# A change to a kernel

A Trainium2 kernel in raw Bass. Each change is traced through the code before it is run; then its result is given, and at the end why.

## The inputs

From the reference program:

~~~python
D_MODEL = 1024
BATCH = 1
SEQ = 256
DEPTH = 2
HEAD_DIM = 64
MOBA_HEADS = 8
SB_HEADS = 8
MOBA_WIDTH = MOBA_HEADS * HEAD_DIM
SB_WIDTH = SB_HEADS * HEAD_DIM
ATTN_IN = 3 * (MOBA_WIDTH + SB_WIDTH)
ATTN_OUT = MOBA_WIDTH + SB_WIDTH
MOBA_BLOCK = 256
MOBA_TOPK = 3
MOBA_Q_CHUNK = 32
SB_Q_BLOCK = 128
ROPE_THETA = 500000.0
ROPE_DIMS = HEAD_DIM // 4
GDN_HEADS = 8
GDN_HEAD_DIM = 128
GDN_WIDTH = GDN_HEADS * GDN_HEAD_DIM
GDN_IN = 4 * GDN_WIDTH + 2 * GDN_HEADS
GDN_CONV = 4
GDN_CHUNK = 64
FFN_HIDDEN = -(-8 * D_MODEL // (3 * 256)) * 256
N_EVEN = (DEPTH + 1) // 2
N_ODD = DEPTH // 2
EPS = 1e-6
CTX_LEN = 256
GRID_W = 64
D_FF = 2816
N_MOD = 9
D_MIX = 1024
F_GROUPS = 4
F_GROUP_DIM = 64
F_W = F_GROUPS * F_GROUP_DIM
CONV_HEADS = 4
CONV_HEAD_DIM = 64
CONV_W = CONV_HEADS * CONV_HEAD_DIM
CONV_K = 3
MLA_HEADS = 8
QK_NOPE = 64
QK_ROPE = 32
V_DIM = 64
Q_LORA = 384
KV_LORA = 256
MLA_OUT = MLA_HEADS * V_DIM
ROPE_BASE = 10000.0
AXIS_ROPE = QK_ROPE // 2
Q_BLOCK = 128
def setup_inputs(seed=0):
    out = dict(first_inputs(seed))
    for name, value in second_inputs(seed + 1).items():
        if name != "x":
            out[name + "_2"] = value
    return out
def setup_inputs(seed=0):
    import zlib
    import numpy as np
    out = dict(_drawn_inputs(seed))
    spreads = {}
    factors = {'norm_mix_g': 2.749,
     'gdn_norm_g': 4.95,
     'ctx_2': 3.817,
     'ffn1_norm_2': 8.0,
     'mix_norm_2': 5.676,
     'q_norm_2': 38.927,
     'kv_norm_2': 41.057,
     'ffn2_norm_2': 42.153,
     'final_norm_2': 8.129}
    for name, (base, spread) in spreads.items():
        noise = np.random.default_rng([zlib.crc32(name.encode()), seed]).standard_normal(out[name].shape)
        drawn = base * np.exp(spread * noise) if base else spread * noise
        out[name] = jnp.asarray(drawn.astype(out[name].dtype))
    for name, factor in factors.items():
        out[name] = (out[name] * factor).astype(out[name].dtype)
    return out
~~~

## The kernel

This version passes the check below. Parts that the changes do not touch are left out, as marked.

~~~python
from contextlib import ExitStack
import numpy as np
import concourse.bass as bass
from concourse import mybir
F32 = mybir.dt.float32
F32R = mybir.dt.float32r
I32 = mybir.dt.int32
ACT = mybir.ActivationFunctionType
ALU = mybir.AluOpType
AX_X = mybir.AxisListType.X
P = 128
D = 1024
KD = D // P
T = 256
NT = T // P
FFN = 2816
EPS = 1e-6
NEG = -1e30
HEADS = 8
DH = 64
SCALE = DH ** -0.5
GD = 128
MLA_QK = 96
# ... lines 24 to 31 left out
FIRST_UNITS = 4
FIRST = 4
HALF = 512
ADA_A, NORM_BANK = 4, 7
W = T + 2
EARLY = 3
# ... lines 38 to 43 stand in the diff
    dict(order=(8, 9, 10, 0, 1, 4, 6, 2, 5, 11, 12, 13, 7, 3), kv=9, kr=11, f=3, q_sums=6, kv_sums=12, q_rstd=7, kv_rstd=13,
         features=(7, 8), turn=12, rope=13, parts={8: (0, 2), 9: (2, 3)}, late=(3, 7)),
)
FFN_PARTS = ((0, 8), (8, 8), (16, 6))
def constants():
# ... lines 49 to 51 left out
    c["ident"] = (p == f) * 1.0
# ... lines 53 to 60 left out
    late = np.where(f <= p, 0.0, NEG)
# ... lines 62 to 66 left out
    swap = np.zeros((P, P))
# ... lines 68 to 101 left out
    at, cols = {}, []
    for name, a in c.items():
        at[name] = (sum(x.shape[1] for x in cols), a.shape[1])
# ... lines 105 to 114 left out
    at = {}
# ... lines 116 to 122 left out
    def __init__(self, kind, weight, kt, n, tokens, row0=0, offsets=None, stride=BODY * P, loads=None, **more):
        self.kind, self.weight, self.kt, self.n, self.tokens = kind, weight, kt, n, tokens
# ... lines 125 to 135 left out
    st = [("setup",), ("modulation", "first", 0, FIRST_UNITS)]
    def ffn(w_in, w_out, layer, tokens, norm, half=None, feeds=None, early=None):
# ... lines 138 to 159 left out
    for layer in range(2):
# ... lines 161 to 182 left out
WIDES = ((6, "attention", 6), (10, "attention", 7), (22, "delta", 7), (26, "delta", 7))
SECOND = 2 * 2 * MOD1
# ... lines 185 to 189 left out
    for unit0, count, first, last in HOSTS:
# ... lines 191 to 265 left out
def build(nc, dram, out, stages):
# ... lines 267 to 270 left out
    with ExitStack() as stack:
# ... lines 272 to 291 left out
        cond_wide = sb("cond_wide", [P, KD, 32])
        wide_rows = [nc.alloc_sbuf_tensor_at(name, [P, KD * 2 * W], F32, offset=int(h_at))
# ... lines 294 to 302 left out
        def at(name, kib, shape, dt=F32):
            offset = (base + 63) // 64 * 64 + int(kib * 1024)
            size = int(np.prod(shape[1:])) * 4
            assert offset + size <= limit, (name, offset + size - limit)
            return nc.alloc_sbuf_tensor_at(name, shape, dt, offset=offset)
# ... lines 308 to 312 left out
        normed = at("normed", 41.5, [P, 4, W])
        rstd_2 = at("rstd_2", 48, [P, 2, W])
        early_hi = at("early_hi", a_at, [P, KD, 2 * W], F32R)
        early_lo = at("early_lo", a_at + 16.125, [P, KD, 2 * W], F32R)
# ... lines 317 to 319 left out
        pos_i = at("pos_i", 56, [P, T], I32)
        ang = at("ang", 57, [P, 3, T])
        ada_first = at("ada_first", 22, [P, FIRST, FIRST_UNITS * HALF])
        y_out = at("y_out", 0, [P, 2, D])
# ... lines 324 to 335 stand in the diff
        qk_first = at("qk_first", 50.125, [P, 6, 2 * T])
        qk_last = at("qk_last", 36, [P, 2, 2 * T])
        inv_l = at("inv_l", 37, [P, 2, 4, P])
# ... lines 339 to 362 left out
        qh = at("qh", 0, [P, HEADS, 2 * T])
        kv = at("kv", 48, [P, HEADS, 2 * T])
        v_tok2 = at("v_tok2", 16, [P, 4, HEADS * DH])
        rot2 = at("rot2", 24, [P, 2, T])
# ... lines 367 to 369 left out
        ps = stack.enter_context(nc.psum_tensor("ps", [P, 8, 2 * T], F32))
        def rows_in(t, a, n):
            return t[:, a:a + KD * n].rearrange("p (k n) -> p k n", k=KD)
# ... lines 373 to 379 stand in the diff
        ident, ones = const("ident"), const("ones")
        s_in0 = sem("conditions_and_unit_matrices_loaded")
        s_in = sem("vectors_loaded")
# ... lines 383 to 400 left out
        s_wide = [sem(f"wide_rows_loaded_{k}") for k in range(2)]
# ... lines 402 to 419 left out
        def event(name):
            if name not in done:
                done[name] = sem(name)
            return done[name]
# ... lines 424 to 432 left out
        def link(eng, ins, who):
            steps[who][1] += 1
            ins.then_inc(steps[who][0], 1)
            eng.wait_ge(*steps[who])
# ... lines 437 to 447 left out
        def scaled_place(feeds, c):
# ... lines 449 to 452 left out
            return hi[:, :, c * W:c * W + W], lo[:, :, c * W:c * W + W]
        def blk(j, n=1):
            return proj[:, j * T:(j + n) * T]
        def wide_load(sp, n, k):
            i = KD * n + k
            if i >= 2:
                sp.wait_ge(event("modulation_rows_multiplied"), KD + i - 1)
# ... lines 460 to 467 stand in the diff
            pe.wait_ge(s_wide[i % 2], 32 * (i // 2 + 1))
# ... lines 469 to 476 stand in the diff
            act.wait_ge(event("modulation_rows_multiplied"), KD * (n + 2))
            nc.scalar.copy(ada_acc[:, 0], ps[:, WIDES[n][2], :]).then_inc(event("modulation_sums_copied"), 1)
        def wide_turned(pe, n):
            pe.wait_ge(event("modulation_sums_copied"), n + 2)
            for q in range(4):
                last = nc.tensor.transpose(ps[:, WIDES[n][2], q * P:(q + 1) * P], ada_acc[:, 0, q * P:(q + 1) * P], ident)
            last.then_inc(event("modulation_sums_turned"), 1)
        def wide_columns(dve, n):
            unit0, _, bank = WIDES[n]
            dve.wait_ge(event("modulation_sums_turned"), n + 2)
            turned = ps[:, bank, :].rearrange("p (q j r) -> p j q r", q=4, r=32)
            for j in range(0, 4, 2):
                u = unit0 + j
                for c in range(1 if u < SECOND else 2):
                    dst = mod1[:, 4 * u:4 * u + 8] if u < SECOND else mod2[:, c, 4 * (u - SECOND):4 * (u - SECOND) + 8]
                    last = nc.vector.tensor_copy(dst.rearrange("p (j q) -> p j q", q=4), turned[:, j:j + 2, :, 0 if u < SECOND else c + 1])
            last.then_inc(s_mod, 4)
        def rows_of(u):
# ... lines 495 to 520 stand in the diff
                    last = mm(bank[:, P:3 * P], q[r, P:T], k[r, :], start=True, stop=True)
                else:
                    mm(bank[:, 0:T], k[r, 0:P], q[r, :], start=True, stop=True)
                    last = mm(bank[:, T:3 * P], k[r, P:T], q[r, P:T], start=True, stop=True)
# ... lines 525 to 532 stand in the diff
                    for n in range(3):
                        last = tr(bank[:, n * P:(n + 1) * P], p[:, n * P:(n + 1) * P], ident)
                else:
                    mm(bank[:, 0:T], const("from"), p[:, 0:T], start=True, stop=False)
                    mm(bank[:, P:T], ones, p[:, T:3 * P], start=False, stop=True)
                    last = mm(bank[:, T:3 * P], const("from"), p[:, T:3 * P], start=True, stop=True)
                last.then_inc(event("middle"), 1)
            def values(u):
# ... lines 541 to 546 stand in the diff
                bank = ps[r, 4 + (u // 2) % 2, :]
                w = pt[:, u % 2]
                mm(bank[:, 0:T], v_tok[:, 0, u * DH:(u + 1) * DH], w[:, 0:T], start=True, stop=False)
# ... lines 550 to 578 stand in the diff
                                         accum_out=stat[:, u, 5:6]).then_inc(event("exps"), 1)
                else:
                    link(act, nc.scalar.activation(p, s, ACT.Abs), "act")
                    link(act, nc.scalar.activation(p, p, ACT.Exp, scale=-1.0), "act")
                    nc.scalar.activation(p, p, ACT.Ln, bias=1.0).then_inc(event("exps"), 1)
            def out_weights(u):
                if u < 8:
                    act.wait_ge(event("middle"), u + 1)
                    nc.scalar.copy(pt[:, u % 2], ps[:, 2 + u % 2, 0:3 * P]).then_inc(event("weights_out"), 1)
# ... lines 588 to 619 stand in the diff
                    link(dve, V.tensor_reduce(stat[:, u, 1:2], s[:, P:3 * P], AX_X, ALU.max), "dve")
                    V.tensor_scalar(stat[:, u, 2:4], stat[:, u, 0:2], -1.0, None, ALU.mult).then_inc(event("scores_scaled"), 1)
                else:
# ... lines 623 to 629 stand in the diff
                    V.tensor_scalar(p[:, P:3 * P], p[:, P:3 * P], stat[:, u, 7:8], None, ALU.mult).then_inc(event("probs"), 1)
                else:
                    link(dve, V.scalar_tensor_tensor(out=p, in0=s, scalar=0.0, in1=p, op0=ALU.max, op1=ALU.add), "dve")
                    V.tensor_tensor(p, p, const("valid"), ALU.mult).then_inc(event("probs"), 1)
            def log_weights(u):
# ... lines 635 to 665 stand in the diff
        def delta_tensor(pe, st):
            mm, tr = nc.tensor.matmul, nc.tensor.transpose
            pe.wait_ge(s_evac, tiles_before(st))
            pe.wait_ge(s_mod, units_before(st))
# ... lines 670 to 788 left out
        def delta_squares(pool, lin):
            for j in range(8):
# ... lines 791 to 793 left out
                nc.gpsimd.tensor_tensor(sq[:, j % 2], blk(2 * j, 2), blk(2 * j, 2), ALU.mult).then_inc(event("qk_squared"), 1)
# ... lines 795 to 895 left out
        def delta_vector(dve, st, split):
# ... lines 897 to 912 left out
            def prepared(gr, s):
                dve.wait_ge(event("decays"), gr + 1)
                bank = lambda n: ps[:, 4 * s + n, :].rearrange("p (m n) -> p m n", m=4)
# ... lines 916 to 922 left out
            def merged(G, level, s):
                if level == 0:
                    dve.wait_ge(event("merge_bx"), G * 14 + s + 1)
                    V.tensor_tensor(inv_x[:, s], spread(ident, 4), ps[:, s, :].rearrange("p (m n) -> p m n", m=4), ALU.subtract)
                    V.tensor_tensor(inv_y[:, s], spread(ident, 4), inv_m[:, s], ALU.subtract).then_inc(event("merged"), 1)
# ... lines 928 to 930 left out
                v, bank = (inv_x, 2 + s) if level < 6 else (inv_y, 4 + s)
                V.tensor_tensor(v[:, s], v[:, s], ps[:, bank, :].rearrange("p (m n) -> p m n", m=4), ALU.subtract).then_inc(event("merged"), 1)
# ... lines 933 to 963 left out
            def gated(gr, s):
# ... lines 965 to 968 left out
                V.tensor_tensor(o_sq[:, s], o_sq[:, s], blk(24 + 2 * gr, 2), ALU.mult).then_inc(event("delta_gated"), 1)
# ... lines 970 to 993 left out
        def delta_gpsimd(pool, st):
            for G in range(2):
                for level in range(7):
                    for s in range(2):
# ... lines 998 to 1001 left out
                        nc.gpsimd.tensor_tensor(inv_m[:, s], inv_l[:, s], spread(const(f"merge{level}"), 4), ALU.mult).then_inc(event("merge_masked"), 1)
# ... lines 1003 to 1008 left out
        def mixer_step_tensor(pe, lin, t):
# ... lines 1010 to 1028 left out
            if t == at_["turn"]:
                pe.wait_ge(s_evac, g0 + at_["kr"] + 1)
                pe.wait_ge(event("latent_rstd"), 2 * layer + 1)
                mm(ps[:, 7, 0:T], const("swap2"), proj2[:, 13, 0:T], start=True, stop=True).then_inc(event("k_rotated"), 1)
# ... lines 1033 to 1041 left out
        def fourier_tokens(pe, layer, i):
            mm = nc.tensor.matmul
            pe.wait_ge(event("fourier_copied"), 4 * layer + 2 * (2 - layer))
            for k in range(NT):
# ... lines 1046 to 1054 stand in the diff
        def mixer_step_scalar(act, lin, t):
            layer = lin.weight[1]
            at_, n_s, g0 = MIXER_STEPS[layer], 2 - layer, lin.g0 - lin.more["first"]
            if t in latent_squares(layer):
# ... lines 1059 to 1073 left out
            for n, width, r, bank, count in sums:
                nc.scalar.activation(r[:, 0:n], r[:, 0:n], ACT.Exp, scale=-0.5).then_inc(event("latent_rstd"), 1)
            if t - 1 in at_["features"]:
                i = at_["features"].index(t - 1)
                act.wait_ge(event("fourier_features"), 4 * layer + i + 1)
                nc.scalar.copy(fm[:, i], ps[:, 4 + i % 2, :].rearrange("p (t n) -> p t n", t=NT)).then_inc(event("fourier_copied"), 1)
            for k in range(*at_["parts"].get(t, (0, 0))):
                latent_hi(act, layer, k)
        def latent_hi(act, layer, k):
            _, dst, c = latent_parts(2 - layer)[k]
            n = 10 * layer + k
            act.wait_ge(event("latent_scaled"), n + 1)
            nc.scalar.copy(lat_hi[:, dst, cols(c)], tmp[:, n % 4]).then_inc(event("latent_hi"), 1)
# ... lines 1087 to 1092 stand in the diff
                nc.scalar.copy(hi[:, 2 + f, 0:n_s * T], cv[:, f, 0:n_s * T]).then_inc(event("conv_hi"), 1)
            conv_out(0)
            for i in range(2 * n_s):
                act.wait_ge(event("fourier_done"), 4 * layer + i + 1)
                nc.scalar.copy(hi[:, i % 2, cols(i // 2)], ps[:, 4 + i, 0:T]).then_inc(event("mixed_hi"), 1)
# ... lines 1098 to 1100 left out
        def latent_scaled(dve, layer, k):
            n_s = 2 - layer
            block_, dst, c = latent_parts(n_s)[k]
            q = dst < 3
            dve.wait_ge(event("latent_rstd"), 2 * layer + (1 if q else 2))
            g = vec_at["q_norm_2"] + 3 * layer + dst if q else vec_at["kv_norm_2"] + 2 * layer + dst - 3
            nc.vector.scalar_tensor_tensor(out=tmp[:, (10 * layer + k) % 4], in0=proj2[:, block_, cols(c)], scalar=vec[:, g:g + 1],
                                           in1=(ssq if q else rstd)[:, cols(c)], op0=ALU.mult, op1=ALU.mult).then_inc(event("latent_scaled"), 1)
        def latent_lo(dve, layer, k):
            _, dst, c = latent_parts(2 - layer)[k]
            n = 10 * layer + k
            dve.wait_ge(event("latent_hi"), n + 1)
            nc.vector.tensor_tensor(lat_lo[:, dst, cols(c)], tmp[:, n % 4], lat_hi[:, dst, cols(c)].bitcast(F32), ALU.subtract).then_inc(event("lat_written"), 1)
# ... lines 1114 to 1128 left out
        def mixer_step_vector(dve, lin, t):
# ... lines 1130 to 1133 left out
            if t == 2:
                dve.wait_ge(event("latents_squared"), 5 * layer + 2)
                V.tensor_tensor(ssq[:, 0:n], sq[:, 0, 0:n], sq[:, 1, 0:n], ALU.add).then_inc(event("latents_added"), 1)
            if t == 3:
                dve.wait_ge(event("latents_squared"), 5 * layer + 3)
                dve.wait_ge(event("latents_added"), 3 * layer + 1)
                V.tensor_tensor(ssq[:, 0:n], ssq[:, 0:n], sq[:, 0, 0:n], ALU.add).then_inc(event("latents_added"), 1)
            if t == at_["kv"] + 2:
                dve.wait_ge(event("latents_squared"), 5 * layer + 5)
                V.tensor_tensor(rstd[:], sq[:, 0, :], sq[:, 1, :], ALU.add).then_inc(event("latents_added"), 1)
# ... lines 1144 to 1149 left out
            if t == at_["rope"]:
                dve.wait_ge(event("k_rotated"), layer + 1)
                link(dve, V.tensor_tensor(tmp2[:], ps[:, 7, 0:T], const("sin2"), ALU.mult), "dve")
                link(dve, V.tensor_tensor(proj2[:, 13, 0:T], proj2[:, 13, 0:T], const("cos2"), ALU.mult), "dve")
                V.tensor_tensor(proj2[:, 13, 0:T], proj2[:, 13, 0:T], tmp2[:], ALU.add).then_inc(event("k_roped"), 1)
# ... lines 1155 to 1161 left out
                dve.wait_ge(s_evac, g0 + t)
                convolved_rows(dve, layer, 1)
        def mixer_vector(dve, st):
            V = nc.vector
# ... lines 1166 to 1172 stand in the diff
                return V.tensor_tensor(lo[:, 2 + f, 0:n_s * T], cv[:, f, 0:n_s * T], hi[:, 2 + f, 0:n_s * T].bitcast(F32), ALU.subtract)
            conv_lo(0)
            for i in range(2 * n_s):
                dve.wait_ge(event("mixed_hi"), 4 * layer + i + 1)
# ... lines 1177 to 1179 left out
        def mla_units(st):
            units = [(h, 0, 0, 2 * T) for h in range(HEADS)]
            return units + ([(h, T, T, T) for h in range(HEADS)] if st[1] == 0 else [])
        def mla_base(st):
            return 0 if st[1] == 0 else 16
        def rotate_query(pe, lin, h):
            L = lin.weight[1]
            pe.wait_ge(s_evac, lin.g0 + h + 1)
            if h == 0:
                pe.wait_ge(event("mixed_lo"), L + 1)
            if h >= 2:
                pe.wait_ge(event("q_roped"), 8 * L + h - 1)
            nc.tensor.matmul(ps[:, 6 + h % 2, 0:T], const("swap2")[0:MLA_QK], qh[0:MLA_QK, h, 0:T], start=True, stop=True).then_inc(event("q_rotated"), 1)
        def turn_values(pe, lin, h):
            L = lin.weight[1]
            pe.wait_ge(s_evac, lin.g0 + h + 1)
            if h >= 2:
                pe.wait_ge(event("v_tok2_written"), 8 * L + h - 1)
            for t in range(4):
                last = nc.tensor.transpose(ps[:, 4 + h % 2, t * P:(t + 1) * P], kv[:, h, t * P:(t + 1) * P], ident)
            last.then_inc(event("v2_turned"), 1)
        def values_taken(act, L, h):
            act.wait_ge(event("v2_turned"), 8 * L + h + 1)
# ... lines 1203 to 1224 stand in the diff
            units, b0, L = mla_units(st), mla_base(st), mixer_base(st)
            h, q0, k0, nk = units[i]
            if i < 2:
                pe.wait_ge(event("q_roped"), 8 * L + 8)
# ... lines 1229 to 1231 left out
            if i < HEADS:
                pe.wait_ge(event("keys_whole"), 8 * L + h + 1)
            for t in range(NT):
                last = nc.tensor.matmul(ps[:, score_bank(st, i, t), 0:nk], qh[0:MLA_QK, h, q0 + t * P:q0 + (t + 1) * P], kv[0:MLA_QK, h, k0:k0 + nk],
# ... lines 1236 to 1240 left out
        def mla_tensor(pe, st, tile):
            mm, tr = nc.tensor.matmul, nc.tensor.transpose
            units, b0, L = mla_units(st), mla_base(st), mixer_base(st)
# ... lines 1244 to 1248 left out
            def middle(i):
                _, _, _, nk = units[i]
                pe.wait_ge(event("mla_probs"), b0 + i + 1)
                if i == 0:
                    pe.wait_ge(event("v_tok2_written"), 8 * L + 8)
# ... lines 1254 to 1288 left out
        def mla_scalar(act, st):
            units, b0, L = mla_units(st), mla_base(st), mixer_base(st)
# ... lines 1291 to 1303 left out
            for i in range(1, n + 2):
                if i < n:
                    exps(i)
                if i >= 3 and i % 2:
                    b = (i - 3) // 2
                    act.wait_ge(event("mla_pair"), b0 // 2 + b + 1)
                    nc.scalar.copy(mixed_rows(st)[0][:, 4 + b % 4, cols(b // 4)], ps[:, 6 + b % 2, 0:T]).then_inc(event("mla_hi"), 1)
                if i < n + 1:
                    nk = units[i - 1][3]
                    act.wait_ge(event("mla_turned"), b0 + i)
                    nc.scalar.copy(pt2[:, (i - 1) % 3, 0:nk // P, 0:P], ps[:, 4, 0:nk].rearrange("p (k n) -> p k n", n=P)).then_inc(event("mla_copied_act"), 1)
# ... lines 1315 to 1352 left out
        def _(sp):
            head = const_at["upto"][0]
            sp.dma_start(consts[:, 0:head], dram["constants"][:, 0:head]).then_inc(s_in0, 16)
            def first_rows(k):
                if k >= FIRST:
                    sp.wait_ge(event("modulation_rows_multiplied"), k - FIRST + 1)
                src = dram["ada_w"][0][k * P:(k + 1) * P, 0:FIRST_UNITS * HALF]
                sp.dma_start(ada_first[:, k % FIRST], src).then_inc(s_first[k % FIRST], 16)
            def load_table(n):
                a, b = (head + (table.shape[1] - head) * (n + i) // 8 for i in range(2))
                sp.dma_start(consts[:, a:b], dram["constants"][:, a:b]).then_inc(s_rest, 16)
            def load_small():
                sp.dma_start(pos_i[:], dram["positions"].to_broadcast([P, T])).then_inc(s_pos, 16)
                sp.dma_start(heads_c[:, 0, :], dram["gdn_a_log"].to_broadcast([P, HEADS])).then_inc(s_rest, 16)
                sp.dma_start(heads_c[:, 1, :], dram["gdn_dt_bias"].to_broadcast([P, HEADS])).then_inc(s_rest, 16)
            def load(lin, j):
                g = lin.g0 + j
                slot = g % RING
                if g >= RING:
                    sp.wait_ge(s_lo, g - RING + 1)
                rows = w_rows(lin)
                dst = raw[:, slot, 0:lin.kt * P].rearrange("p (k n) -> p k n", k=lin.kt)
                for to, col, n in lin.pieces(j):
                    sp.dma_start(dst[:, :, to:to + n], rows[:, :, col:col + n]).then_inc(s_raw[slot], 16)
# ... lines 1377 to 1382 left out
            def unit_pair(unit, k):
# ... lines 1384 to 1386 left out
                if used > 0:
                    sp.wait_ge(s_ada_use, used)
                sp.dma_start(ada_raw[:, k % 2], w[:, 2 * k:2 * k + 2, col:col + HALF]).then_inc(s_ada_in[k % 2], 16)
# ... lines 1390 to 1395 left out
            for i, st in enumerate(stages):
# ... lines 1397 to 1400 left out
                elif st[0] == "modulation":
                    for k in range(2):
                        first_rows(k)
                    sp.dma_start(x_in[:], dram["x"][0].rearrange("(t p) d -> p t d", p=P)).then_inc(s_xin, 16)
                    sp.dma_start(ctx_in[:], dram["ctx_2"][0].rearrange("(t p) d -> p t d", p=P)).then_inc(s_xin, 16)
                    for k in range(2, KD):
                        first_rows(k)
                elif st[0] in ("attention", "delta"):
# ... lines 1409 to 1414 left out
                    for n, k in wides[2:]:
                        wide_load(sp, n, k)
            rows = out[0].rearrange("(t p) d -> p t d", p=P)
            for half in range(2):
                sp.wait_ge(s_outc, half + 1)
                sp.wait_ge(event("output_scaled_2"), half + 1)
                cut = slice(half * D // 2, (half + 1) * D // 2)
                sp.dma_start(rows[:, :, cut], y_out[:, :, cut]).then_inc(s_out, 16)
            sp.wait_ge(s_out, 32)
        @block.gpsimd
        def _(pool):
            for st in stages:
# ... lines 1427 to 1434 stand in the diff
                        pool.wait_ge(s_sq, k + 1)
                        if k:
                            pool.wait_ge(event("input_squares_added"), k)
                            last = nc.gpsimd.tensor_tensor(ssq[:], ssq[:], sq[:, k % 2, :], ALU.add)
# ... lines 1439 to 1446 left out
        def _(pe):
            mm, tr = nc.tensor.matmul, nc.tensor.transpose
            def tile(lin, j, h_waits, part=None):
# ... lines 1450 to 1454 left out
                src = lin.more.get("source", "h")
# ... lines 1456 to 1517 left out
            def waits(lin):
                src = lin.more.get("source", "h")
# ... lines 1520 to 1560 left out
            for st in stages:
                if isinstance(st, Linear):
                    linear(st)
                elif st[0] == "setup":
                    pe.wait_ge(s_in0, 16 * (1 + len(VECTOR_TILES[0])))
                    tr(ps[:, 0, 0:P], vec_in[:, 0, :], ident).then_inc(s_vecT, 1)
# ... lines 1567 to 1641 left out
        def _(act):
            A = nc.scalar.activation
            def split(lin, j):
# ... lines 1645 to 1649 left out
                nc.scalar.copy(w_hi[:, slot, 0:n], raw[:, slot, 0:n]).then_inc(s_hi, 1)
            def convolved(lin, j):
                act.wait_ge(event("conv_done"), j + 1)
                A(proj[:, j * T:(j + 1) * T], y_conv[:, j % 2], ACT.Silu).then_inc(s_silu, 1)
            def epilogue(lin, j):
# ... lines 1655 to 1657 left out
                if lin.kind == "swiglu":
# ... lines 1659 to 1671 left out
                    else:
# ... lines 1673 to 1679 left out
                        nc.scalar.copy(a_hi[:, j // 2, a0:a0 + n], a_f[:, (j // 2) % 2, 0:n]).then_inc(s_ahi, 1)
                elif lin.kind == "query":
                    act.wait_ge(s_evac, lin.g0)
                    act.wait_ge(event("conv_mixed"), 2 * lin.weight[1] + 2)
                    act.wait_ge(s_tile, g + 1)
                    nc.scalar.copy(qh[0:MLA_QK, j, 0:n], ps[0:MLA_QK, slot, 0:n]).then_inc(s_evac, 1)
                elif lin.kind == "project":
                    act.wait_ge(s_tile, g + 1)
                    nc.scalar.copy(proj[:, j * T:(j + 1) * T], ps[:, slot, 0:n]).then_inc(s_evac, 1)
# ... lines 1689 to 1711 left out
            for st in stages:
                if isinstance(st, Linear):
                    for j in range(st.n):
                        nxt = tile_of(st.g0 + j + AHEAD + 1)
                        if nxt and not held(st, nxt):
                            split(*nxt)
                        epilogue(st, j)
                        if st.kind in ("delta_in", "delta_gate", "delta_ab"):
# ... lines 1720 to 1728 stand in the diff
                        for m in late:
                            k, c = norm_parts(norm, st)[m]
                            i = norm[4]["subs"] + m
                            act.wait_ge(s_nt, i + 1)
                            A(h_hi[:, k, cols(c)], tmp[:, i % 4], ACT.Identity, bias=coef[:, c, 1, k:k + 1]).then_inc(s_nhi, 1)
                        if st.g0 + j == 20:
                            act.wait_ge(s_ang, 1)
                            A(rope[:, 1, :], ang[:, 0, :], ACT.Sin).then_inc(s_rope, 1)
                            A(rope[:, 0, :], ang[:, 1, :], ACT.Sin, scale=-1.0, bias=const("half_pi")).then_inc(s_rope, 1)
                elif st[0] == "setup":
                    act.wait_ge(s_zero, 1)
                    for t, rows in enumerate(VECTOR_TILES):
                        r = 0
                        for name, k in rows:
                            if name.startswith("b_mod_2"):
                                layer = 1 if name.endswith("'") else 0
                                src = dram["b_mod_2"][layer:layer + 1]
                            else:
                                src = dram[name]
# ... lines 1748 to 1758 left out
                    for k in range(KD):
                        act.wait_ge(s_xT, k + 1)
                        nc.scalar.copy(x[:, k, :], ps[:, X_BANKS[k % 4], :]).then_inc(s_xcopy, 1)
# ... lines 1762 to 1765 left out
                elif st[0] == "modulation":
# ... lines 1767 to 1771 left out
                    nc.scalar.copy(ada_acc[:, 0], ps[:, ADA_A, :]).then_inc(event("modulation_sums_copied"), 1)
# ... lines 1773 to 1826 left out
        def _(dve):
# ... lines 1828 to 1852 left out
            def ada_sum(unit):
                dve.wait_ge(s_ada_T, row_unit[unit] + 1)
                for c in range(1 if unit < SECOND else 2):
                    dst = mod1[:, 4 * unit:4 * unit + 4] if unit < SECOND else mod2[:, c, 4 * (unit - SECOND):4 * (unit - SECOND) + 4]
# ... lines 1857 to 1888 left out
            def epilogue(lin, j):
                g, slot = split_slot(lin, j)
                n = lin.tokens
                bank = ps[:, slot, 0:n]
# ... lines 1893 to 1916 left out
                if half is not None:
# ... lines 1918 to 1934 left out
                    if kind in ("delta_ab", "delta_gate"):
                        dve.wait_ge(s_evac, g + 1)
                        V.tensor_scalar(blk(32 if kind == "delta_ab" else 24 + j), z[:, 0:T], z[:, T:T + 1], None, ALU.add).then_inc(event("gate_blocks"), 1)
# ... lines 1938 to 1943 left out
                if kind == "swiglu":
# ... lines 1945 to 1947 left out
                    if j % 2:
                        dve.wait_ge(s_tile, g + 1)
                        dve.wait_ge(s_silu, lin.silu0 + pair + 1)
                        V.tensor_tensor(a_f[:, pair % 2, 0:n], silu_g[:, pair % 2, 0:n], bank, ALU.mult).then_inc(s_evac, 1 if lin.more["early"] and pair == 1 else 2)
# ... lines 1952 to 1965 left out
                elif kind == "mixer_in":
                    V.tensor_copy(proj2[:, mixer_block(lin, j), 0:n], bank).then_inc(s_evac, 1)
                elif kind == "key_value":
                    V.tensor_copy(kv[:, j, 0:n], bank).then_inc(s_evac, 1)
# ... lines 1970 to 2020 left out
            def norm_lo(norm, lin, m):
# ... lines 2022 to 2024 left out
                V.scalar_tensor_tensor(out=normed_rows(norm)[1][:, k, cols(c)], in0=tmp[:, i % 4], scalar=coef[:, c, 1, k:k + 1],
                                       in1=normed_rows(norm)[0][:, k, cols(c)].bitcast(F32), op0=ALU.add, op1=ALU.subtract).then_inc(s_h, 1)
# ... lines 2027 to 2044 left out
            for st in stages:
                if isinstance(st, Linear):
# ... lines 2047 to 2053 left out
                    for j in range(st.n):
# ... lines 2055 to 2059 left out
                        for unit, k in pairs_at.get(st.g0 + j, ()):
                            ada_rows(unit, k)
                        if st.g0 + j == 16:
                            angles()
                        if st.kind in ("delta_in", "delta_gate", "delta_ab"):
# ... lines 2065 to 2084 stand in the diff
                        norm, late = late_parts(st, j)
                        for m in late:
                            norm_part(norm, st, m)
                        for m in late:
# ... lines 2089 to 2160 left out
def kernel(**inputs):
# ... lines 2162 to 2166 left out
    dram = {name: nc.dram_tensor(f"in_{name}", list(a.shape), mybir.dt.from_np(a.dtype), kind="ExternalInput").ap()
# ... lines 2168 to 2172 left out
~~~

## The check

Each version is built for the chip and then run in the instruction-level simulator with its race detector on. The run must end, and the outputs must be finite and agree with the reference within bounds. A version can fail by a data race, a semaphore race, a deadlock, NaN or inf, wrong values, a read of memory that it has not written, or a refusal by the build. The simulator fills memory that was never written with NaN and refuses most reads of bytes that still belong to an earlier tile.

## Change 1, to the kernel above

~~~diff
--- before.py
+++ after.py
@@ -38,6 +38,8 @@
 HOST_MARGIN = 6
 LN_EXP = "natural_log_exp_and_others"
 SUMS_AFTER = 0
+ROPE_ORDER = (0, 4, 1, 5, 2, 6, 3, 7)
+WIDES_FIRST = 2
 MIXER_STEPS = (
     dict(order=(8, 9, 10, 11, 12, 13, 0, 1, 4, 6, 2, 5, 7, 3), kv=3, kr=5, f=6, q_sums=6, kv_sums=6, q_rstd=7, kv_rstd=7,
          features=(7, 8, 9, 10), turn=8, rope=9, parts={8: (0, 2), 9: (2, 4), 10: (4, 6), 11: (6, 8), 12: (8, 10)}),
@@ -324,12 +326,12 @@
         proj = at("proj", 0, [P, 33 * T])
         rope = at("rope", 60, [P, 2, T])
         v_tok = at("v_tok", 33, [P, NT, D])
-        sc = at("sc", 41, [P, 2, 3 * P])
-        scn = at("scn", 44, [P, 2, 3 * P])
-        pr = at("pr", 47, [P, 2, 3 * P])
-        pt = at("pt", 50, [P, 2, 3 * P])
-        rot = at("rot", 53, [P, 2, T])
-        stat = at("stat", 55, [P, 16, 8])
+        sc = at("sc", 41, [P, 3, 3 * P])
+        scn = at("scn", 45.5, [P, 2, 3 * P])
+        pr = at("pr", 48.5, [P, 3, 3 * P])
+        pt = at("pt", 53, [P, 2, 3 * P])
+        rot = at("rot", 56, [P, 2, T])
+        stat = at("stat", 58, [P, 16, 8])
         y_conv = at("y_conv", 33, [P, 2, T])
         gates = at("gates", 35, [P, 8, 2, HEADS])
         z_conv = at("z_conv", 45.75, [P, 2, T])
@@ -373,7 +375,7 @@
         h_hi, h_lo = (rows_in(t, 0, 2 * T) for t in h_rows)
         h_both = [rows_in(t, 0, 2 * W) for t in h_rows]
         h_one = [[rows_in(t, i * KD * W, W) for t in h_rows] for i in range(2)]
-        wide_one = [rows_in(t, KD * W, W) for t in wide_rows]
+        wide_one = [t[:, KD * W:KD * W + 4 * HALF] for t in wide_rows]
         def const(name, k=None):
             a, n = const_at[name]
             return consts[:, a:a + n] if k is None else consts[:, a + k * T:a + (k + 1) * T]
@@ -460,8 +462,7 @@
             for j in range(2):
                 name, layer, col = modulation_rows(WIDES[n][0] + 2 * j)
                 src = dram[name][layer][k * P:(k + 1) * P, col:col + 2 * HALF]
-                dst = wide_one[i % 2][:, KD // 2 * j:KD // 2 * (j + 1), 0:T]
-                sp.dma_start(dst, src.rearrange("p (a n) -> p a n", a=KD // 2)).then_inc(s_wide[i % 2], 16)
+                sp.dma_start(wide_one[i % 2][:, 2 * HALF * j:2 * HALF * (j + 1)], src).then_inc(s_wide[i % 2], 16)
         def wide_products(pe, n, k):
             i = KD * n + k
             bank = WIDES[n][2]
@@ -469,8 +470,8 @@
             if k == 0 and any(w[2] == bank for w in WIDES[:n]):
                 pe.wait_ge(s_mod, 4 + max(w[0] for w in WIDES[:n] if w[2] == bank))
             for j in range(4):
-                last = nc.tensor.matmul(ps[32 * j:32 * j + 32, bank, :].rearrange("p (a n) -> p a n", a=2), cond_wide[:, k, :],
-                                        wide_one[i % 2][:, 2 * j:2 * j + 2, 0:T], start=(k == 0), stop=(k == KD - 1))
+                last = nc.tensor.matmul(ps[32 * j:32 * j + 32, bank, :], cond_wide[:, k, :],
+                                        wide_one[i % 2][:, HALF * j:HALF * (j + 1)], start=(k == 0), stop=(k == KD - 1))
             last.then_inc(event("modulation_rows_multiplied"), 1)
         def wide_copied(act, n):
             act.wait_ge(s_mod, WIDES[n][0])
@@ -495,26 +496,31 @@
             r = (u % 2) * DH
             q = u // 2 if u < 8 else 12 + (u - 8) // 2
             return slice(r, r + DH), q, q + 4
+        def wide_end(n):
+            return KD * n + KD - 1 - WIDES_FIRST
         def attention_tensor(pe, st):
             mm, tr = nc.tensor.matmul, nc.tensor.transpose
+            wide_products(pe, 0, 0)
             pe.wait_ge(s_evac, tiles_before(st))
             pe.wait_ge(s_mod, units_before(st))
             pe.wait_ge(s_rope, 2)
-            for j in range(4):
-                mm(ps[:, j, :], const("swap"), blk(2 * j, 2), start=True, stop=True).then_inc(event("rotated"), 1)
-            for m in range(4):
+            for n, j in enumerate((0, 4, 2, 6)):
+                mm(ps[:, 2 + n, :], const("swap"), blk(j, 2), start=True, stop=True).then_inc(event("rotated"), 1)
+            def turn_token_values(m):
+                if m:
+                    pe.wait_ge(event("v_tok_written"), m)
                 for i in range(2):
                     v = (8 if m < 2 else 20) + 2 * (m % 2) + i
                     for t in range(NT):
-                        last = tr(ps[:, 4 + m, (2 * i + t) * P:(2 * i + t + 1) * P], proj[:, v * T + t * P:v * T + (t + 1) * P], ident)
+                        last = tr(ps[:, 7, (2 * i + t) * P:(2 * i + t + 1) * P], proj[:, v * T + t * P:v * T + (t + 1) * P], ident)
                 last.then_inc(event("values_turned"), 1)
             def scores(u):
                 r, q, k = rows_of(u)
                 q, k = blk(q), blk(k)
                 bank = ps[:, u % 2, :]
-                if u < 2:
-                    pe.wait_ge(event("roped"), 8)
-                else:
+                if u < 8:
+                    pe.wait_ge(event("roped"), 2 * (u // 2) + 2)
+                if u >= 2:
                     pe.wait_ge(event("scores_scaled"), u - 1)
                 if u < 8:
                     mm(bank[:, 0:P], q[r, 0:P], k[r, 0:P], start=True, stop=True)
@@ -525,8 +531,10 @@
                 last.then_inc(event("scores"), 1)
             def middle(u):
                 bank = ps[:, 2 + u % 2, :]
-                p = pr[:, u % 2]
+                p = pr[:, u % 3]
                 pe.wait_ge(event("probs"), u + 1)
+                if u < 2:
+                    pe.wait_ge(event("roped"), 4)
                 if u >= 2:
                     pe.wait_ge(event("weights_out"), u - 1)
                 if u < 8:
@@ -541,6 +549,7 @@
                 pe.wait_ge(event("weights_out"), u + 1)
                 if u == 0:
                     pe.wait_ge(event("v_tok_written"), 4)
+                    pe.wait_ge(event("roped"), 8)
                 if u % 2 == 0 and u >= 4:
                     pe.wait_ge(s_h, st[1] + u // 2 - 1)
                 r = slice((u % 2) * DH, (u % 2 + 1) * DH)
@@ -550,29 +559,35 @@
                 last = mm(bank[:, P:T], v_tok[:, 1, u * DH:(u + 1) * DH], w[:, T:3 * P], start=False, stop=True)
                 if u % 2:
                     last.then_inc(event("pair_attended"), 1)
+            turn_token_values(0)
+            wide_products(pe, 0, 1)
             scores(0)
-            for i in range(18):
+            for i in range(19):
+                if i >= 3:
+                    values(i - 3)
                 if i + 1 < 16:
                     scores(i + 1)
+                if 1 <= i < 4:
+                    turn_token_values(i)
                 if 1 <= i < 17:
                     middle(i - 1)
-                    if i == 1:
+                n, k = divmod(WIDES_FIRST + i, KD)
+                if n < 2:
+                    if n and k == 0:
                         pe.wait_ge(event("v_tok_written"), 4)
-                    wide_products(pe, (i - 1) // KD, (i - 1) % KD)
-                if i >= 2:
-                    values(i - 2)
-                if i == KD + 2:
-                    wide_turned(pe, 0)
-            wide_turned(pe, 1)
+                    wide_products(pe, n, k)
+                for n in range(2):
+                    if i == wide_end(n) + 2:
+                        wide_turned(pe, n)
         def attention_scalar(act, st):
             act.preload_act_table_set(LN_EXP)
-            for m in range(4):
+            def token_values_taken(m):
                 act.wait_ge(event("values_turned"), m + 1)
                 dst = v_tok[:, :, 2 * m * P:(2 * m + 2) * P].rearrange("p t (i n) -> p i t n", i=2)
-                nc.scalar.copy(dst, ps[:, 4 + m, :].rearrange("p (i t n) -> p i t n", i=2, t=NT)).then_inc(event("v_tok_written"), 1)
+                nc.scalar.copy(dst, ps[:, 7, :].rearrange("p (i t n) -> p i t n", i=2, t=NT)).then_inc(event("v_tok_written"), 1)
             def exps(u):
                 act.wait_ge(event("scores_scaled"), u + 1)
-                s, p = sc[:, u % 2], pr[:, u % 2]
+                s, p = sc[:, u % 3], pr[:, u % 3]
                 if u < 8:
                     nc.scalar.activation(p[:, 0:P], s[:, 0:P], ACT.Exp, bias=stat[:, u, 2:3], accum_out=stat[:, u, 4:5])
                     nc.scalar.activation(p[:, P:3 * P], s[:, P:3 * P], ACT.Exp, bias=stat[:, u, 3:4],
@@ -588,32 +603,39 @@
                 else:
                     act.wait_ge(event("log_weights"), u - 7)
                     nc.scalar.activation(pt[:, u % 2], scn[:, u % 2], ACT.Exp).then_inc(event("weights_out"), 1)
-            for i in range(18):
+            token_values_taken(0)
+            for i in range(19):
                 if i < 16:
                     exps(i)
-                if 1 <= i < 17:
-                    out_weights(i - 1)
-                if i >= 3 and i % 2:
-                    b = (i - 3) // 2
+                if 1 <= i < 4:
+                    token_values_taken(i)
+                if 2 <= i < 18:
+                    out_weights(i - 2)
+                if i >= 4 and i % 2 == 0:
+                    b = (i - 4) // 2
                     act.wait_ge(event("pair_attended"), b + 1)
                     nc.scalar.copy(h_one[0][0][:, b, 0:T], ps[:, 4 + b % 2, 0:T]).then_inc(event("att_hi"), 1)
-                if i == KD + 1:
-                    wide_copied(act, 0)
-            wide_copied(act, 1)
+                for n in range(2):
+                    if i == wide_end(n) + 1:
+                        wide_copied(act, n)
         def attention_vector(dve, st):
             V = nc.vector
-            for j in range(8):
-                dve.wait_ge(event("rotated"), j // 2 + 1)
-                link(dve, V.tensor_tensor(rot[:, j % 2], ps[:, j // 2, (j % 2) * T:(j % 2 + 1) * T], rope[:, 1, :], ALU.mult), "dve")
-                dve.wait_ge(event("rope_cos_part"), j + 1)
-                V.tensor_tensor(blk(j), blk(j), rot[:, j % 2], ALU.add).then_inc(event("roped"), 1)
+            def roped(n):
+                j = ROPE_ORDER[n]
+                bank = 2 + (0, 2, 1, 3)[j // 2]
+                dve.wait_ge(event("rotated"), bank - 1)
+                if n >= 2:
+                    dve.wait_ge(event("roped"), n - 1)
+                link(dve, V.tensor_tensor(rot[:, n % 2], ps[:, bank, (j % 2) * T:(j % 2 + 1) * T], rope[:, 1, :], ALU.mult), "dve")
+                dve.wait_ge(event("rope_cos_part"), n + 1)
+                V.tensor_tensor(blk(j), blk(j), rot[:, n % 2], ALU.add).then_inc(event("roped"), 1)
             def front(u):
                 dve.wait_ge(event("scores"), u + 1)
-                if u >= 2:
-                    dve.wait_ge(event("probs"), u - 1)
-                if u >= 10:
-                    dve.wait_ge(event("sb_masked"), u - 9)
-                s, bank = sc[:, u % 2], ps[:, u % 2, 0:3 * P]
+                if u >= 3:
+                    dve.wait_ge(event("probs"), u - 2)
+                if u >= 11:
+                    dve.wait_ge(event("sb_masked"), u - 10)
+                s, bank = sc[:, u % 3], ps[:, u % 2, 0:3 * P]
                 if u < 8:
                     link(dve, V.scalar_tensor_tensor(out=s, in0=bank, scalar=SCALE, in1=const("causal"), op0=ALU.mult, op1=ALU.add), "dve")
                     V.tensor_reduce(stat[:, u, 0:1], s[:, 0:P], AX_X, ALU.max)
@@ -623,7 +645,7 @@
                     V.tensor_scalar(s, bank, SCALE, None, ALU.mult).then_inc(event("scores_scaled"), 1)
             def probabilities(u):
                 dve.wait_ge(event("exps"), u + 1)
-                s, p = sc[:, u % 2], pr[:, u % 2]
+                s, p = sc[:, u % 3], pr[:, u % 3]
                 if u < 8:
                     link(dve, V.reciprocal(stat[:, u, 6:8], stat[:, u, 4:6]), "dve")
                     V.tensor_scalar(p[:, 0:P], p[:, 0:P], stat[:, u, 6:7], None, ALU.mult)
@@ -635,31 +657,36 @@
                 dve.wait_ge(event("middle"), u + 1)
                 dve.wait_ge(event("sb_masked"), u - 7)
                 V.tensor_tensor(scn[:, u % 2], scn[:, u % 2], ps[:, 2 + u % 2, 0:3 * P], ALU.subtract).then_inc(event("log_weights"), 1)
+            roped(0)
+            roped(1)
             front(0)
-            for i in range(18):
+            for i in range(19):
+                if i < 3:
+                    roped(2 * i + 2)
+                    roped(2 * i + 3)
                 if 1 <= i < 17:
                     probabilities(i - 1)
                 if i + 1 < 16:
                     front(i + 1)
                 if 8 <= i - 1 < 16:
                     log_weights(i - 1)
-                if i >= 3 and i % 2:
-                    b = (i - 3) // 2
+                if i >= 4 and i % 2 == 0:
+                    b = (i - 4) // 2
                     dve.wait_ge(event("att_hi"), b + 1)
                     V.tensor_tensor(h_one[0][1][:, b, 0:T], ps[:, 4 + b % 2, 0:T], h_one[0][0][:, b, 0:T].bitcast(F32), ALU.subtract).then_inc(s_h, 1)
-                if i == KD + 3:
-                    wide_columns(dve, 0)
-            wide_columns(dve, 1)
+                for n in range(2):
+                    if i == wide_end(n) + 3:
+                        wide_columns(dve, n)
         def attention_gpsimd(pool, st):
             pool.wait_ge(s_rope, 2)
-            for j in range(8):
-                pool.wait_ge(event("rotated"), j // 2 + 1)
+            for j in ROPE_ORDER:
+                pool.wait_ge(event("rotated"), (1, 3, 2, 4)[j // 2])
                 nc.gpsimd.tensor_tensor(blk(j), blk(j), rope[:, 0, :], ALU.mult).then_inc(event("rope_cos_part"), 1)
             for u in range(8, 16):
                 pool.wait_ge(event("scores_scaled"), u + 1)
                 if u >= 10:
                     pool.wait_ge(event("weights_out"), u - 1)
-                nc.gpsimd.tensor_tensor(scn[:, u % 2], sc[:, u % 2], const("invalid"), ALU.add).then_inc(event("sb_masked"), 1)
+                nc.gpsimd.tensor_tensor(scn[:, u % 2], sc[:, u % 3], const("invalid"), ALU.add).then_inc(event("sb_masked"), 1)
         def head_t(kind, h, c=None):
             b = blk(8 * kind + h)
             return b if c is None else b[:, c * P:(c + 1) * P]
@@ -1046,9 +1073,6 @@
                 mm(ps[:, 4 + i, 0:T], fm[:, i, k, 0:P], const("dft_cos", k), start=(k == 0), stop=False)
                 last = mm(ps[:, 4 + i, 0:T], fm[:, i, k, P:T], const("dft_sin", k), start=False, stop=(k == NT - 1))
             last.then_inc(event("fourier_done"), 1)
-        def late_latents(lin, j):
-            a, b = MIXER_STEPS[lin.weight[1]].get("late", (0, 0))
-            return range(min(a + j, b), min(a + j + 1, b))
         def latent_squares(layer):
             kv0 = MIXER_STEPS[layer]["kv"]
             return (0, 1, 2, kv0, kv0 + 1)
@@ -1087,6 +1111,8 @@
         def mixer_scalar(act, st):
             layer, n_s = st[1], 2 - st[1]
             hi = mixed_rows(st)[0]
+            for k in range(*MIXER_STEPS[layer].get("late", (0, 0))):
+                latent_hi(act, layer, k)
             act.wait_ge(s_tile, tiles_before(st))
             def conv_out(f):
                 act.wait_ge(event("conv_mixed"), 2 * layer + f + 1)
@@ -1166,7 +1192,12 @@
             layer, n_s = st[1], 2 - st[1]
             hi, lo = mixed_rows(st)
             dve.wait_ge(s_evac, tiles_before(st))
+            late = range(*MIXER_STEPS[layer].get("late", (0, 0)))
+            for k in late:
+                latent_scaled(dve, layer, k)
             conv_gated(layer, 1)
+            for k in late:
+                latent_lo(dve, layer, k)
             dve.wait_ge(event("conv_mixed"), 2 * layer + 2)
             def conv_lo(f):
                 dve.wait_ge(event("conv_hi"), 2 * layer + f + 1)
@@ -1203,22 +1234,14 @@
             v = ps[:, 4 + h % 2, :].rearrange("p (t n) -> p t n", t=4)[:, :, DH:P]
             nc.scalar.copy(v_tok2[:, :, h * DH:(h + 1) * DH], v).then_inc(event("v_tok2_written"), 1)
             nc.scalar.copy(kv[DH:MLA_QK, h, :], proj2[DH:MLA_QK, 13, :]).then_inc(event("keys_whole"), 1)
-        def query_sin_part(dve, L, h):
-            r = slice(DH, MLA_QK)
-            dve.wait_ge(event("q_rotated"), 8 * L + h + 1)
-            nc.vector.tensor_tensor(rot2[r, h % 2], ps[r, 6 + h % 2, 0:T], const("sin2")[r], ALU.mult).then_inc(event("q_sin_part"), 1)
-        def query_cos_parts(pool, L):
-            r = slice(DH, MLA_QK)
-            for h in range(HEADS):
-                q = qh[r, h, 0:T]
-                pool.wait_ge(event("q_rotated"), 8 * L + h + 1)
-                nc.gpsimd.tensor_tensor(q, q, const("cos2")[r], ALU.mult).then_inc(event("q_cos_part"), 1)
         def query_roped(dve, L, h):
+            V = nc.vector
             r = slice(DH, MLA_QK)
             q = qh[r, h, 0:T]
-            dve.wait_ge(event("q_sin_part"), 8 * L + h + 1)
-            dve.wait_ge(event("q_cos_part"), 8 * L + h + 1)
-            nc.vector.tensor_tensor(q, q, rot2[r, h % 2], ALU.add).then_inc(event("q_roped"), 1)
+            dve.wait_ge(event("q_rotated"), 8 * L + h + 1)
+            V.tensor_tensor(rot2[r, h % 2], ps[r, 6 + h % 2, 0:T], const("sin2")[r], ALU.mult)
+            link(dve, V.tensor_tensor(q, q, const("cos2")[r], ALU.mult), "dve")
+            V.tensor_tensor(q, q, rot2[r, h % 2], ALU.add).then_inc(event("q_roped"), 1)
         def score_bank(st, i, t):
             return (tiles_before(st) + 2 * (i % 2) + t) % RING
         def mla_scores(pe, st, i):
@@ -1427,8 +1450,6 @@
                 if isinstance(st, Linear):
                     if st.kind == "delta_in":
                         delta_squares(pool, st)
-                    if st.kind == "query":
-                        query_cos_parts(pool, st.weight[1])
                     continue
                 if st[0] == "setup":
                     for k in range(KD):
@@ -1720,9 +1741,6 @@
                             delta_step_scalar(act, st, j)
                         if st.kind == "mixer_in":
                             mixer_step_scalar(act, st, st.more["first"] + j)
-                        if st.kind == "query":
-                            for k in late_latents(st, j):
-                                latent_hi(act, st.weight[1], k)
                         if st.kind == "key_value" and j >= 3:
                             values_taken(act, st.weight[1], j - 3)
                         norm, late = late_parts(st, j)
@@ -2065,20 +2083,10 @@
                             delta_step_vector(dve, st, j)
                         if st.kind == "mixer_in":
                             mixer_step_vector(dve, st, st.more["first"] + j)
-                        if st.kind == "query":
-                            for k in late_latents(st, j):
-                                latent_scaled(dve, st.weight[1], k)
-                            if j >= 1:
-                                for k in late_latents(st, j - 1):
-                                    latent_lo(dve, st.weight[1], k)
-                            if j >= 3:
-                                query_sin_part(dve, st.weight[1], j - 3)
-                            if j >= 4:
-                                query_roped(dve, st.weight[1], j - 4)
-                        if st.kind == "key_value" and j < 4:
-                            if j < 3:
-                                query_sin_part(dve, st.weight[1], HEADS - 3 + j)
-                            query_roped(dve, st.weight[1], HEADS - 4 + j)
+                        if st.kind == "query" and j >= 3:
+                            query_roped(dve, st.weight[1], j - 3)
+                        if st.kind == "key_value" and j < 3:
+                            query_roped(dve, st.weight[1], HEADS - 3 + j)
                         if st.kind == "key_value" and j == HEADS - 1:
                             mla_maxima(dve, stages[stages.index(st) + 1], 0)
                         epilogue(st, j)
~~~

### Trace

1. Hunks in order.
 - Constants: ROPE_ORDER and WIDES_FIRST=2.
 - SBUF: sc and pr go to three slots; scn, pr, pt, rot and stat move.
 - wide_one becomes a flat 2048-column view; its loads and products follow.
 - attention_tensor: wide product hoisted, swap results in banks 2..5, values turned through bank 7 only, values(u) one trip later, 19 trips.
 - ACT, DVE and Pool attention loops: matching skew, `% 3` indices, new waits.
 - late_latents removed; latents 3..6 of layer 1 move into the mixer stage.
 - Query rope moves wholly to DVE; q_sin_part and q_cos_part go.

2. Space. [P,3,384] fp32 is 4608 B: sc 41..45.5, scn 45.5..48.5, pr 48.5..53, pt 53..56, rot 56..58, stat 58..58.5; rope starts at 60. The fields abut. rot and stat now cover pos_i (56..57) and ang (57..60). Can ang still be live? Its readers are the ACT Sin operations that raise s_rope; PE has `pe.wait_ge(s_rope, 2)` before the swaps, and DVE writes rot only after `rotated`. stat comes later still. pos_i feeds ang, so it is older. Closed.

3. Wide view. KD*W=2064, plus 2048 is 4112, inside 4128 columns. Load j writes 1024 columns at 1024j; product j reads 512 at 512j, the same column order as before. Output is 32 partitions at 0/32/64/96 of one bank, fp32, 512 columns: one full bank, legal. By the Trainium skill's PSUM page a first matmul clears bits per bank and quadrant, so the four groups do not disturb each other. The flat load now crosses the two pad columns of each W-row but the last; the row contents around them were already overwritten, and later users of those rows come after the products. Any pad value kept across this stage would be in omitted lines; none is printed.

4. Hoisted `wide_products(pe, 0, 0)`: it precedes the s_evac and s_mod waits. It waits on s_wide[0] >= 32, and writes bank 6. Is bank 6 still in use by the previous linear? Printed users nearby are ADA_A=4 and NORM_BANK=7. Rotate_query uses 6+h%2 and turn_values 4+h%2 beside ring tiles, so the linear ring does not appear to reach 6. The bank of the hosted unit transposes and the SP gate on loads 0 and 1 are in omitted lines. No conflict is printed.

5. Rope mapping. Swaps: blk 0,1 in bank 2; 4,5 in 3; 2,3 in 4; 6,7 in 5. DVE `2 + (0, 2, 1, 3)[j // 2]` gives 2,4,3,5 for j//2=0..3, which matches. Its wait bank-1 is 1,3,2,4, equal to Pool's tuple. Pool and DVE share ROPE_ORDER, so rope_cos_part n+1 is block n's own. rot[n%2] is rewritten after `roped` >= n-1, the add of n-2. Scores(0) needs blocks 0 and 4: roped 2. Scores(2): 1 and 5, roped 4. Scores(6): roped 8. All match.

6. Banks reused after rope: middle(0), middle(1) write 2 and 3 after roped 4, when n=0..3 (blocks 0,4,1,5) have been read. Values(0) writes bank 4 after roped 8, and bank 5 comes later on PE. Scores use 0 and 1, evacuated. Bank 7: turn m waits v_tok_written m; wide n=1 starts at trip 6 with v_tok_written 4. Ordered.

7. Triple slots. front(u) overwrites sc of u-3: probs u-2 covers probabilities(u-3) and, through it, exps; `sb_masked` u-10 covers Pool's unit u-3 (u=11 needs 1, unit 8). exps(u) overwrites pr of u-3, which PE's middle(u-3) reads. Is ACT ordered after it? ACT trip u-1 runs out_weights(u-3) before exps(u), and that waits on middle u-2; for units 8 and up it waits on log_weights, which waited on middle. Closed.

8. pt[u%2]: out_weights(u) overwrites what values(u-2) reads. PE trip u+1 runs values(u-2), then middle(u), and middle(u) gates the copy. The TensorE page says matmuls complete in program order, so the semaphore covers both. scn is held by Pool's weights_out u-1. Middle's banks are held by weights_out u-1, value banks by s_h.

9. Deadlock over trips. Trip 0: DVE does roped(0), roped(1), front(0), then roped 2 and 3, front(1); PE scores(1) needs only roped 2. Trip 1: scores(2) needs roped 4 and scaled 1, both earlier; turn(1) needs taken(0); middle(0) needs probs 1, from exps(0). Trip 3: values(0) needs weights_out 1 (ACT trip 2, after middle(0) in PE trip 1), v_tok_written 4. That fourth copy is token_values_taken(3), in ACT trip 3, needing values_turned 4, from PE turn_token_values(3), in PE trip 3. But values(0) stands first in PE trip 3, ahead of turn(3). Can anything else raise v_tok_written to 4? Only four turns exist: turn(0) before the loop, turns 1, 2, 3 at trips 1, 2, 3.

10. That order checked against the diff: the loop body is `if i >= 3: values(i - 3)`, then `scores(i + 1)`, then `if 1 <= i < 4: turn_token_values(i)`. At i=3, values(0) executes `pe.wait_ge(event("v_tok_written"), 4)`, as `u == 0` keeps that line. PE has issued turns 0, 1 and 2, so values_turned is at most 3. ACT can raise v_tok_written to 3, then stops in token_values_taken(3) on values_turned >= 4. PE waits for ACT and ACT for PE. The event name is used by no other printed producer, and the attention stage of this kernel is the first and only kind with it. No schedule escapes, since PE waits in queue order.

11. Remaining places. wide_end is 5 and 13: copies at trips 6 and 14, turns at 7 and 15, columns at 8 and 16; ada_acc is reused after s_mod 10. Late latents n=13..16 use four distinct tmp slots, and ACT waits only on DVE there; whether conv_gated touches tmp is omitted. Query rope: rotate_query(h) waits q_roped h-1, covering rot2 reuse; all operands start at partition 64; heads 0..4 then 5..7 make eight.

12. Weighing. The buffer rotations and rope map hold. The cycle at trip 3 is certain: values(0) needs four value copies, while the fourth transposition is queued behind it on PE. It is expected to stop the first attention stage before any output, ahead of the possible faults in omitted lines.

Verdict before the run: it deadlocks (chance of passing: 3 in 100).

### Result

The version deadlocked.

~~~text
DeadlockException: Deadlock detected!
simulate(): machine quiescent with 19 timeline(s) still parked — deadlock:
  Core 0: PE waits for ACT, ACT waits for PE.
  Core 0: PE is stuck at I-2644 (EventSemaphore, just before kernel.py:558): v_tok_written (Sem166) is 3 and must be >= 4. ACT I-18541 (TensorCopy, kernel.py:587) would
~~~

## Trying a fix

Steps 9 and 10 found this fault. The message's v_tok_written (Sem166), 3 where 4 is needed, is PE's wait in values(0); ACT's TensorCopy at line 587 is token_values_taken(3). A repair can issue turn_token_values(3) ahead of values(0). The message is cut after "would".

~~~diff
--- before.py
+++ after.py
@@ -564,10 +564,10 @@
             scores(0)
             for i in range(19):
+                if 1 <= i < 4:
+                    turn_token_values(i)
                 if i >= 3:
                     values(i - 3)
                 if i + 1 < 16:
                     scores(i + 1)
-                if 1 <= i < 4:
-                    turn_token_values(i)
                 if 1 <= i < 17:
                     middle(i - 1)
~~~

PE trip 3 now transposes the fourth group after v_tok_written 3, which ACT raises in trip 2. ACT can then copy it and release values(0). Trips 1 and 2 wait only for copies of the preceding ACT trip, so no new cycle appears. No space or count changes. The remaining risk is a fault hidden behind the deadlock: the flat wide loads over pad columns, or tmp in the omitted conv_gated. Chance of passing: 84 in 100.

The patched version passed the check.

The run confirms that the order inside the trip was the fault; on a chip the patched version was not run. The patch cures it and keeps the skew, but `scores(2)` to `scores(4)` now queue behind a turn. "Trips 1 and 2 wait only for copies of the preceding ACT trip" is false for trip 1: `token_values_taken(0)` precedes ACT's loop. The pad columns and `conv_gated` were guesses at left-out lines.

## Why change 1 failed

The rule comes from the code: a queue cannot pass a wait whose count depends on instructions placed behind it in the same queue. Before the change, all four groups of transposes stood ahead of PE's loop, so the same wait was safe. The cycle does not depend on timing, and the Trainium skill's page on debugging hangs lists unsatisfiable semaphore waits as a cause, so a chip would hang too.

The trace in hindsight. Steps 9 and 10 decided it, and they hold.

The recounts hold as well: `wide_end` is 5 and 13, 2064 + 2048 = 4112 within 4128, and the `roped` counts for scores are 2, 4, 6 and 8.

Step 4 rested on left-out lines for bank 6 and for the load gate, step 3 for the pad columns, and step 11 for `conv_gated` and `tmp`. The patched version, which differs from the failing one only in where the turn is called, settles these doubts as far as the check reaches. The trace named no second fault.

To carry over. When producer work is moved from before a loop into its trips, compare each consumer's wait count with the producers already issued at that point of the same queue, in the order of calls inside the trip.
